# Transformer block with rotary sink attention, forgetting attention and gated convolutional feed-forward

A Trainium2 kernel in raw Bass, and a series of changes to it. Each change is traced through the code, then its result is given.

The kernel runs one transformer block on 256 tokens of width 2048, with one hand-written instruction stream per engine and semaphores between them. The sync queue loads weight tiles into a four-slot ring `raw`; Scalar rounds each tile into `hi`, Vector forms the remainder in `lo`, and the tensor engine multiplies with both parts, so `hi_done`, `lo_done` and `mm_done` count tiles. After a prologue (norm, gates, group-A keys and values) four quads of 16 tiles run, and the attention of quad j - 1 is finished inside quad j. Pool copies the per-quad key and value slices and fills `key_bias`, which overlays the tables `cos_t`, `sin_t`, `diag`, `tri_f` and `tri`. The output projection, the convolution-gated feed-forward and the final norm follow.

## The inputs

The reference program's inputs, by name, type and shape:

~~~text
x: float32 [1, 256, 2048]
norm_mix: float32 [1, 2048]
w_in: float32 [1, 2048, 4624]
sinks: float32 [1, 16]
b_f: float32 [1, 16]
w_o: float32 [1, 2048, 2048]
norm_ffn: float32 [1, 2048]
w_up: float32 [1, 2048, 11264]
conv_w: float32 [1, 3, 11264]
conv_b: float32 [1, 11264]
w_down: float32 [1, 5632, 2048]
norm_final: float32 [2048]
~~~

## The kernel

This version passes the check below. Parts that the changes do not touch are left out, as marked.

~~~python
import numpy as np
import concourse.bass as bass
from concourse import mybir
from contextlib import ExitStack
F32 = mybir.dt.float32
R32 = mybir.dt.float32r
ALU = mybir.AluOpType
ACT = mybir.ActivationFunctionType
AX = mybir.AxisListType
P = 128
D = 2048
S = 256
KB = D // P
MT = S // P
HD = 64
NKV = 4
NH = 16
F = 5632
FB = F // P
EPS = 1e-5
QSCALE = HD ** -0.5
COL_QA, COL_KA, COL_VA = 0, 1024, 1280
COL_QF, COL_KF, COL_VF, COL_F = 1536, 2560, 3584, 4608
RING = 4
WARM = 8
WARM_AGAIN = (6, 3)
LEAD = 3
TILE = 1024
VA_COLS = 256 + NH
SLOT = 4 * VA_COLS
QUADS = 4
UP_STEPS = FB // 2
QUAD_STEPS = 8
UP_DVE_STEPS = 8
GROUPS = D // 512
DOWN_TILES = FB // 2
T_KA = 4
T_QUAD = 8
QUAD_TILES = 16
T_WO = T_QUAD + QUADS * QUAD_TILES
PAIRS = KB // 2
T_UP = T_WO + GROUPS * PAIRS
UP_TILES = 8
T_DOWN = T_UP + UP_STEPS * UP_TILES
OUT_CUTS = (0, 512, 1024, 1536, D)
UP_SPLITS = [[], [4], [5], [6], [], [8], [9], [10]]
LAST = RING
T_END = T_DOWN + GROUPS * DOWN_TILES
WO_ORDER = [(0, 0), (0, 1), (0, 2), (0, 4), (0, 5), (0, 6), (1, 0), (1, 1), (0, 3), (0, 7),
            (1, 2), (1, 4), (1, 5), (1, 6), (1, 3), (1, 7)] + [(n, p) for n in (2, 3) for p in range(PAIRS)]
WO_LAST = [max(s for s, (g, _) in enumerate(WO_ORDER) if g == n) for n in range(GROUPS)]
WO_FIRST = [min(s for s, (g, _) in enumerate(WO_ORDER) if g == n) for n in range(GROUPS)]
NEXT = QUAD_TILES
PE_SCORES = 13
SOFTMAX = 14
DVE_NORM_A = 15
ACT_EXP = {15: 0, NEXT: 1}
DVE_NORM = {NEXT: 0, NEXT + 1: 1}
TURN_A = NEXT + 1
TURN = {NEXT + 2: 0, NEXT + 3: 1}
PE_VALUES = NEXT + 4
EVACUATE = NEXT + 5
BIAS_SLOTS = [6, 9, 10, 11]
X_THEN = [3, 7, 11]
class Steps:
    def __init__(self, eng, sem):
        self.eng, self.sem, self.base, self.k, self.i, self.per = eng, sem, 0, 0, 0, 0
    def loop(self, i, first, per):
        self.base, self.k = self.base + self.k - first * per, 0
        self.i, self.per = i, per
    def end(self, passes_end):
        assert self.k == self.per, f"steps per pass: {self.k}"
        self.base, self.k, self.i, self.per = self.base + passes_end * self.per, 0, 0, 0
    def done(self, ins):
        ins.then_inc(self.sem, 1)
        self.k += 1
    def wait(self):
        self.eng.wait_ge(self.sem, self.i * self.per + (self.base + self.k))
class Sbuf:
    def __init__(self, nc):
        self.nc, self.cursor = nc, (nc.sbuf_base + 63) // 64 * 64
    def place(self, name, shape, dt=F32):
        t = self.nc.alloc_sbuf_tensor_at(name, shape, dt, offset=self.cursor)
        self.cursor += (4 * int(np.prod(shape[1:])) + 31) // 32 * 32
        return t
def program(nc, x, norm_mix, w_in, sinks, b_f, w_o, norm_ffn, w_up, conv_w, conv_b, w_down, norm_final,
            ident_c, tri_c, mask_b_c, cos_c, sin_c, out):
    ctx = ExitStack()
    with ctx:
        sbuf = Sbuf(nc)
        sb = sbuf.place
        def ps(name, shape):
            return ctx.enter_context(nc.psum_tensor(name, shape, F32))
        def sem(name):
            return ctx.enter_context(nc.semaphore(name))
# ... lines 96 to 137 left out
        stat_a = sb("stat_a", [P, 5, 8])
        stat_f = sb("stat_f", [P, 2, 3, 4])
        bf_b = sb("bf_b", [P, NH])
        key_bias_at = sbuf.cursor
        cos_t = sb("cos_t", [P, S])
        sin_t = sb("sin_t", [P, S])
        diag = sb("diag", [P, MT, P])
        tri_f = sb("tri_f", [P, S])
        tri = sb("tri", [P, S], R32)
        sbuf.cursor = key_bias_at
        key_bias = sb("key_bias", [P, NH, 384])
        assert key_bias_at <= region_end and sbuf.cursor <= nc.sbuf_usable_end
        sbuf.cursor = region_end
# ... lines 151 to 172 left out
        d_w = [sem(f"d_w{i}") for i in range(RING)]
        d_x = [sem(f"d_x{i}") for i in range(4)]
        d_bias = [sem(f"d_bias{i}") for i in range(4)]
        d_id, d_nrm, d_cnv, d_cst, d_tab, d_gf, d_out = (sem(n) for n in (
            "d_id", "d_nrm", "d_cnv", "d_cst", "d_tab", "d_gf", "d_out"))
        hi_done, lo_done, mm_done = sem("hi_done"), sem("lo_done"), sem("mm_done")
        act_step, dve_step, pool_step = sem("act_step"), sem("dve_step"), sem("pool_step")
        cst_t, cst_c = sem("cst_t"), sem("cst_c")
        x_t, xhi, xlo = sem("x_t"), sem("xhi"), sem("xlo")
        half_s, kq_s, evac_d, evac_a = sem("half_s"), sem("kq_s"), sem("evac_d"), sem("evac_a")
        ones_s = sem("ones_s")
        rms1_root, rms1_done, diag_done, rms1_ps, r1b_done = (sem(n) for n in (
            "rms1_root", "rms1_done", "diag_done", "rms1_ps", "r1b_done"))
        f_abs, f_ln, nlf_s, fcum_ps, fcum_s, nft_ps, nft_s, nft_out, bias_s = (sem(n) for n in (
            "f_abs", "f_ln", "nlf_s", "fcum_ps", "fcum_s", "nft_ps", "nft_s", "nft_out",
            "bias_s"))
        tri_s, kta_s, swap_s, krope_s, nsink_s, quad_s, fq_s = (sem(n) for n in (
# ... lines 190 to 199 left out
        nft_dram = nc.dram_tensor("nft_dram", (NH, S), F32).ap()
# ... lines 201 to 204 left out
        def narrow(t, slot):
            return t[:, slot, 0:TILE].rearrange("p (c n) -> p c n", c=4)
        def wide(t, slot):
            return t[:, slot, 0:TILE].rearrange("p (c n) -> p c n", c=2)
        def with_gates(t, slot):
            return t[:, slot].rearrange("p (c n) -> p c n", c=4)
# ... lines 211 to 232 left out
        def tap(j, b, n=1):
            return cst[:, bass.ds(32 + 88 * j + b, n)]
        block = ctx.enter_context(nc.Block())
        @block.sync
        def _(sp):
            def load_x(c):
                for m in range(MT):
                    sp.dma_start(nat[:, m, c * 512:(c + 1) * 512],
                                 x[0, m * P:(m + 1) * P, c * 512:(c + 1) * 512]).then_inc(d_x[c], 16)
            load_x(0)
            sp.dma_start(rows[0:KB, 0], norm_mix.rearrange("a (b p) -> (a b) p", p=P)).then_inc(d_nrm, 16)
            for c in range(4):
                if c == 1:
                    load_x(1)
                    load_x(2)
                if c == 2:
                    load_x(3)
                sp.dma_start(with_gates(raw, c)[:, :, 0:256], win[c][:, :, COL_VA:COL_VA + 256]).then_inc(d_w[c], 16)
                sp.dma_start(with_gates(raw, c)[:, :, 256:VA_COLS], win[c][:, :, COL_F:COL_F + NH]).then_inc(d_w[c], 16)
            def load(t, slot, dst, src):
                sp.wait_ge(lo_done, t - (RING - 1))
                sp.dma_start(dst, src).then_inc(d_w[slot], 16)
            def load_unit(t, w, col, kts=range(4)):
                for k, kt in enumerate(kts):
                    load(t + k, k, narrow(raw, k), w[kt][:, :, bass.ds(col, 256)])
            load_unit(T_KA, win, COL_KA, range(2))
            for dst, src in ((cos_t[:], cos_c), (sin_t[:], sin_c), (tri_f[:], tri_c), (mask_b[:], mask_b_c)):
                sp.dma_start(dst, src).then_inc(d_tab, 16)
            for k in range(2, 4):
                load(T_KA + k, k, narrow(raw, k), win[k][:, :, COL_KA:COL_KA + 256])
            with sp.Fori(0, QUADS) as j:
                for n, col in enumerate((COL_QA, COL_KF, COL_QF, COL_VF)):
                    load_unit(j * QUAD_TILES + (T_QUAD + 4 * n), win, j * 256 + col)
            for s, (n, pair) in enumerate(WO_ORDER):
                load(T_WO + s, s % RING, wide(raw, s % RING), wo[pair][:, :, n * 512:(n + 1) * 512])
            with sp.Fori(0, UP_STEPS) as i:
                load_unit(i * UP_TILES + T_UP, wup, i * 256)
                load_unit(i * UP_TILES + (T_UP + 4), wup, i * 256 + F)
            with sp.Fori(0, GROUPS // 2) as g:
                for k in range(2 * DOWN_TILES):
                    n, kt = divmod(k, DOWN_TILES)
                    load(g * (2 * DOWN_TILES) + (T_DOWN + k), k % RING, wide(raw, k % RING),
                         wdn[kt][:, :, bass.ds(g * 1024 + n * 512, 512)])
            for m in range(MT):
                for k in (1, 0, 2, 3):
                    if k == 0 and m == 1:
                        continue
                    if k == 0:
                        sp.wait_ge(fin_a, 1)
                    else:
                        sp.wait_ge(fin_d, 3 * m + k)
                    cols = slice(OUT_CUTS[k], OUT_CUTS[k + 1])
                    sp.dma_start(out[0, m * P:(m + 1) * P, cols], nat[:, m, cols]).then_inc(d_out, 16)
            sp.wait_ge(d_out, 128)
        @block.gpsimd
        def _(pool):
            pool.memset(ones[:], 1.0).then_inc(ones_s, 1)
            for j in range(3):
                pool.dma_start(rows[0:2 * FB, 1 + j], conv_w[0, j].rearrange("(b p) -> b p", p=P)).then_inc(d_cnv, 16)
            pool.dma_start(rows[0:2 * FB, 4], conv_b.rearrange("a (b p) -> (a b) p", p=P)).then_inc(d_cnv, 16)
            for dst, src in ((nsink[:, 0], sinks[0].partition_broadcast(P)), (nsink[:, 1], sinks[0].partition_broadcast(P)), (bf_b[:], b_f[0].partition_broadcast(P))):
                pool.dma_start(dst, src).then_inc(d_cst, 16)
            for c in range(4):
                pool.wait_ge(d_x[c], 32)
            pool.wait_ge(evac_a, 1)
            pool.wait_ge(va_s, 2)
            pool.wait_ge(nlf_s, 2)
            pool.wait_ge(fcum_s, 1)
            pool.wait_ge(nsink_s, 1)
            def copy_group_a(j):
                pool.tensor_copy(kq[:], kta[:, bass.ds(j, 1), :].rearrange("p a n -> p (a n)"))
                pool.tensor_copy(vq, va[:, :, bass.ds(j * HD, HD)])
                pool.tensor_copy(nsq[:].rearrange("p h g e -> p g e h"),
                                 nsink[:, :, bass.ds(j * 4, 4)].rearrange("p g (e h) -> p g e h", h=2)).then_inc(quad_s, 1)
            pool.tensor_copy(fq[:], fcum[:, :, 0:4]).then_inc(fq_s, 1)
            pool.wait_ge(nft_s, 1)
            pool.dma_start(nft_dram, nft[:]).then_inc(nft_out, 16)
            pool.wait_ge(nft_out, 16)
            for n in range(4):
                pool.dma_start(key_bias[:, 4 * n:4 * n + 4, P:384],
                               nft_dram[4 * n:4 * n + 4].partition_broadcast(P)).then_inc(d_bias[n], 16)
            pool.wait_ge(kta_s, 4)
            copy_group_a(0)
            with pool.Fori(1, QUADS) as j:
                pool.wait_ge(mixlo_s, j * 2)
                copy_group_a(j)
                pool.tensor_copy(fq[:], fcum[:, :, bass.ds(j * 4, 4)]).then_inc(fq_s, 1)
            pool.wait_ge(mm_done, T_DOWN)
            pool.dma_start(gfin[:], norm_final.partition_broadcast(P)).then_inc(d_gf, 16)
        @block.scalar
        def _(act):
            act.dma_start(ident[:], ident_c).then_inc(d_id, 16)
            act.dma_start(rows[KB:2 * KB, 0], norm_ffn.rearrange("a (b p) -> (a b) p", p=P)).then_inc(d_nrm, 16)
            st = Steps(act, act_step)
            def split_hi(t, slot):
                act.wait_ge(d_w[slot], (t - slot) * (16 // RING) + 32)
                if not (isinstance(t, int) and t < RING):
                    act.wait_ge(mm_done, t - (RING - 1))
                n = SLOT if isinstance(t, int) and t < T_KA else TILE
                act.activation(hi[:, slot, 0:n], raw[:, slot, 0:n], ACT.Copy).then_inc(hi_done, 1)
            act.wait_ge(cst_t, 1)
            act.activation(cst[:, 0:2 * KB], pj[:, 3, 0:2 * KB], ACT.Copy).then_inc(cst_c, 1)
            act.wait_ge(cst_c, 1)
            for c in range(KB):
# ... lines 337 to 339 left out
                if c in X_THEN:
                    split_hi(X_THEN.index(c), X_THEN.index(c))
            def rope_swap(scale):
                part = rope_a[:].rearrange("p a n -> p (a n)")
                for o in range(0, P, 32):
                    i = o ^ 32
                    ins = act.activation(swap[o:o + 32].rearrange("p a n -> p (a n)"), part[i:i + 32], ACT.Copy, scale=scale)
                ins.then_inc(swap_s, 1)
            def cross_half(pair, dst):
                act.activation(dst[:], pj[:, 2 * pair:2 * pair + 2, S:2 * S], ACT.Copy).then_inc(half_s, 1)
            def values(bank, dst):
                act.activation(dst[:, 0], bank[:, 0:S], ACT.Copy, scale=r1c[:, 0:1])
                act.activation(dst[:, 1], bank[:, S:2 * S], ACT.Copy, scale=r1c[:, 1:2]).then_inc(evac_a, 1)
            split_hi(3, 3)
            act.wait_ge(d_x[3], 32)
# ... lines 355 to 363 left out
            for s in range(4):
# ... lines 365 to 371 left out
                if s == 1:
                    act.wait_ge(evac_a, 1)
                    act.activation(va[0:64, 1], va[64:128, 0], ACT.Copy).then_inc(va_s, 1)
                    act.activation(va[64:128, 1], va[0:64, 2], ACT.Copy).then_inc(va_s, 1)
                    act.wait_ge(f_abs, 1)
                    st.done(act.activation(fg[:, 2], fg[:, 1], ACT.Exp, scale=-1.0))
                    st.wait()
                    act.activation(fg[:, 3], fg[:, 2], ACT.Ln, bias=1.0).then_inc(f_ln, 1)
                if s == 2:
                    act.wait_ge(rms1_ps, 1)
                    act.activation(r1b[:], sc_ps[:, 0, 0:S], ACT.Copy).then_inc(r1b_done, 1)
                if s == 3:
                    act.wait_ge(mm_done, T_KA + 4)
                    cross_half(1, rope_a)
                    act.wait_ge(fcum_ps, 1)
                    act.activation(fcum[:].rearrange("p a n -> p (a n)"), tr_ps[:, 0, 0:MT * NH], ACT.Copy,
                                   scale=-1.0).then_inc(fcum_s, 1)
            def attention(s, q):
                if s == SOFTMAX:
                    act.wait_ge(maxa_s, q + 1)
                    for i in range(8):
                        act.activation(prob_a[:, i], sc_a[:, i], ACT.Exp, bias=stat_a[:, 0, i:i + 1],
                                       accum_out=stat_a[:, 1, i:i + 1])
                    act.activation(stat_a[:, 3], stat_a[:, 2], ACT.Exp).then_inc(expa_s, 1)
                if s in ACT_EXP:
                    p = ACT_EXP[s]
                    act.wait_ge(negmax_s, q * 2 + (p + 1))
                    for t, (c0, c1) in enumerate(((0, 128), (128, 384))):
                        for h in range(2):
                            pr = prob_f[:, p, h, c0:c1]
                            ins = act.activation(pr, pr, ACT.Exp, bias=stat_f[:, p, 0, 2 * t + h:2 * t + h + 1],
                                                 accum_out=stat_f[:, p, 1, 2 * t + h:2 * t + h + 1])
                    ins.then_inc(exp_s, 1)
                if s == TURN_A:
                    act.wait_ge(pt_ps, q * 3 + 1)
                    act.activation(prob_t[:, 0:1024].rearrange("p (h n) -> p h n", h=2), tr_ps[:], ACT.Copy).then_inc(pt_s, 1)
                if s in TURN:
                    p = TURN[s]
                    act.wait_ge(pt_ps, q * 3 + (p + 2))
                    act.activation(turned_f[:, p], tr_ps[:, :, 0:384], ACT.Copy).then_inc(pt_s, 1)
                if s == EVACUATE:
                    for n, chunk in enumerate((0, 8)):
                        act.wait_ge(pv_s, q * 2 + (n + 1))
                        act.activation(mix_hi[:, bass.ds(q * 2 + chunk, 2), :].rearrange("p a n -> p (a n)"), tr_ps[:, n],
                                       ACT.Copy).then_inc(mixhi_s, 1)
            def quad(j, attend):
                for s in range(QUAD_TILES):
                    if s in (8, 12):
                        act.wait_ge(mm_done, j * QUAD_TILES + (T_QUAD + s))
                        if attend:
                            act.wait_ge(sf_s, j * 2)
                        if s == 8:
                            cross_half(1, kf)
                        else:
                            cross_half(0, qf)
                    split_hi(j * QUAD_TILES + (T_QUAD + s + LEAD), (s + LEAD) % RING)
                    if s == 4:
                        act.wait_ge(mm_done, j * QUAD_TILES + (T_QUAD + 4))
                        act.wait_ge(krope_s, j + 1)
                        cross_half(0, rope_a)
                    if s == 6:
                        act.wait_ge(evac_d, j * 3 + 2)
                        rope_swap(QSCALE)
                    if attend:
                        attention(s + NEXT, j - 1)
                    elif s == 0:
                        act.wait_ge(evac_d, 1)
                        rope_swap(1.0)
                    elif s == 2:
                        act.wait_ge(krope_s, 1)
                        for h in range(2):
                            for e in range(2):
                                act.activation(kta[h * 64:h * 64 + 64, e::2, :], qa[e * 64:e * 64 + 64],
                                               ACT.Copy).then_inc(kta_s, 1)
                    elif s == 1:
                        act.wait_ge(nft_ps, 1)
                        act.activation(nft[:], sc_ps[0:NH, 1, 0:S], ACT.Copy).then_inc(nft_s, 1)
                        act.wait_ge(cst_t, 2)
                        act.activation(cst[:, 2 * KB:384], tr_ps[:, 1, 128:480], ACT.Copy).then_inc(cst_c, 1)
                    elif s == 3:
                        act.activation(small[:, 24:25], eps, ACT.Exp)
                    attention(s, j)
                    if s == 15:
                        act.wait_ge(mm_done, j * QUAD_TILES + (T_QUAD + 16))
                        values(pj[:, 2], vf)
# ... lines 457 to 459 left out
            def y_squares(n):
                if n > 0:
                    act.wait_ge(ysq_s, MT * n)
                for m in range(MT):
                    act.wait_ge(y_s, 2 * n + m + 1)
                    act.activation(ysq[:, m], nat[:, m, n * 512:(n + 1) * 512], ACT.Square,
                                   accum_out=ss2[:, m, n:n + 1]).then_inc(ysq_s, 1)
            def y_hi(n):
                for b in range(4):
                    k = 4 * n + b
                    if b % 2 == 0:
                        act.wait_ge(yt_ps, 2 * n + b // 2 + 1)
                    act.activation(act_hi[:, k], yt_banks[b // 2][:, (b % 2) * S:(b % 2 + 1) * S], ACT.Copy,
                                   scale=g2[:, k:k + 1]).then_inc(yhi_s, 1)
# ... lines 474 to 480 left out
            def up_step(i, first):
                for s in range(UP_TILES):
# ... lines 483 to 489 left out
                    if first and s == 3:
                        act.wait_ge(r2_ps, 1)
                        act.activation(r2b[:], pj[:, 2, 0:S], ACT.Copy).then_inc(r2b_s, 1)
                    if s in (3, 7):
                        v = s // 4
                        act.wait_ge(mm_done, i * UP_TILES + (T_UP + s + 1))
                        for b in range(2):
                            act.activation(up_r[:, b], up_banks[v][b][:, S:2 * S], ACT.Copy).then_inc(upr_s, 1)
                        split_hi(i * UP_TILES + (T_UP + s + RING), s % RING)
                        for b in range(2):
# ... lines 500 to 507 left out
                    if s == 7:
                        for b in range(2):
                            act.wait_ge(gated_s, i * 2 + (b + 1))
                            act.activation(g_hi[:, bass.ds(i * 2 + b, 1), :].rearrange("p a n -> p (a n)"), silu[:, b],
                                           ACT.Copy).then_inc(ghi_s, 1)
            up_step(0, True)
            with act.Fori(1, UP_STEPS) as i:
# ... lines 515 to 543 left out
        def _(dve):
            st = Steps(dve, dve_step)
            def split_lo(t, slot):
                dve.wait_ge(hi_done, t + 1)
                n = SLOT if isinstance(t, int) and t < T_KA else TILE
                dve.tensor_tensor(lo[:, slot, 0:n], raw[:, slot, 0:n], hi[:, slot, 0:n].bitcast(F32),
                                  ALU.subtract).then_inc(lo_done, 1)
# ... lines 551 to 570 left out
            split_lo(6, 2)
            dve.wait_ge(d_tab, 64)
            dve.tensor_copy(tri[:], tri_f[:]).then_inc(tri_s, 1)
            def join_halves(pair, dst, n):
                dve.wait_ge(half_s, n)
                dve.tensor_tensor(dst[:], dst[:], pj[:, 2 * pair:2 * pair + 2, 0:S], ALU.add).then_inc(evac_d, 1)
                dve.wait_ge(evac_d, n)
            def rope(dst, scale):
                st.done(dve.scalar_tensor_tensor(rope_a[:], rope_a[:], scale,
                                                 cos_r[:].unsqueeze(1).broadcast_to([P, 2, S]), ALU.mult, ALU.mult))
                st.done(dve.tensor_tensor(swap[:], swap[:], sin_r[:].unsqueeze(1).broadcast_to([P, 2, S]), ALU.mult))
                st.wait()
                return dve.tensor_tensor(dst[:], rope_a[:], swap[:], ALU.add)
            for s in range(4):
                split_lo(T_KA + s + LEAD, (s + LEAD) % RING)
                if s == 1:
# ... lines 587 to 590 left out
                    st.wait()
                    dve.scalar_tensor_tensor(fg[:, 1], fg[:, 0], -1.0, fg[:, 0], ALU.mult, ALU.max).then_inc(f_abs, 1)
                    st.done(dve.tensor_scalar(fg[:, 4], fg[:, 0], 0.0, None, ALU.min))
                    dve.wait_ge(f_ln, 1)
                    st.wait()
                    st.done(dve.tensor_tensor(fg[:, 5], fg[:, 3], fg[:, 4], ALU.subtract))
                    st.wait()
                    dve.tensor_copy(nlf_hi[:], fg[:, 5]).then_inc(nlf_s, 1)
                    dve.wait_ge(nlf_s, 1)
                    dve.tensor_tensor(nlf_lo[:], fg[:, 5], nlf_hi[:].bitcast(F32), ALU.subtract).then_inc(nlf_s, 1)
                if s == 2:
                    dve.wait_ge(r1b_done, 1)
                    st.done(dve.tensor_tensor(cos_r[:], cos_t[:], r1b[:], ALU.mult))
                    st.done(dve.tensor_tensor(sin_r[:], sin_t[:], r1b[:], ALU.mult))
                    st.wait()
                if s == 3:
                    join_halves(1, rope_a, 1)
            def attention(s, q):
                if s == SOFTMAX:
                    dve.wait_ge(quad_s, q + 1)
                    dve.wait_ge(sa_s, q + 1)
                    nsv = nsq[:].rearrange("p h g e -> p (h g e)")
                    st.done(dve.tensor_reduce(stat_a[:, 0], sc_a, AX.X, ALU.max, negate=True))
                    st.wait()
                    st.done(dve.tensor_tensor(stat_a[:, 0], stat_a[:, 0], nsv, ALU.min))
                    st.wait()
                    dve.tensor_tensor(stat_a[:, 2], stat_a[:, 0], nsv, ALU.subtract).then_inc(maxa_s, 1)
                for p in range(2) if s == SOFTMAX else ():
                    dve.wait_ge(fq_s, q + 1)
                    dve.wait_ge(bias_s, 4)
                    dve.wait_ge(sf_s, q * 2 + (p + 1))
                    bias = key_bias[:, bass.ds(q * 4, 4), :]
                    for t, (c0, c1) in enumerate(((0, 128), (128, 384))):
                        for h in range(2):
                            i = 2 * p + h
                            ins = dve.scalar_tensor_tensor(prob_f[:, p, h, c0:c1], fox_banks[p][h][:, c0:c1],
                                                           fq[:, t, i:i + 1], bias[:, i, c0:c1], ALU.add, ALU.add)
                    ins.then_inc(read_s, 1)
                    dve.wait_ge(read_s, q * 2 + (p + 1))
                    for t, (c0, c1) in enumerate(((0, 128), (128, 384))):
                        ins = dve.tensor_reduce(stat_f[:, p, 0, 2 * t:2 * t + 2], prob_f[:, p, :, c0:c1], AX.X, ALU.max,
                                                negate=True)
                    ins.then_inc(negmax_s, 1)
                if s == DVE_NORM_A:
                    dve.wait_ge(expa_s, q + 1)
                    st.done(dve.tensor_tensor(stat_a[:, 1], stat_a[:, 1], stat_a[:, 3], ALU.add))
                    st.wait()
                    st.done(dve.reciprocal(stat_a[:, 4], stat_a[:, 1]))
                    st.wait()
                    dve.tensor_tensor(prob_a, prob_a, stat_a[:, 4].unsqueeze(2).broadcast_to([P, 8, P]),
                                      ALU.mult).then_inc(proba_s, 1)
                if s in DVE_NORM:
                    p = DVE_NORM[s]
                    dve.wait_ge(exp_s, q * 2 + (p + 1))
                    st.done(dve.reciprocal(stat_f[:, p, 2], stat_f[:, p, 1]))
                    st.wait()
                    for t, (c0, c1) in enumerate(((0, 128), (128, 384))):
                        pr = prob_f[:, p, :, c0:c1]
                        ins = dve.tensor_tensor(pr, pr, stat_f[:, p, 2, 2 * t:2 * t + 2].unsqueeze(2).broadcast_to([P, 2, c1 - c0]),
                                                ALU.mult)
                    ins.then_inc(prob_s, 1)
                if s == EVACUATE:
                    for n, chunk in enumerate((0, 8)):
                        dve.wait_ge(mixhi_s, q * 2 + (n + 1))
                        mh = mix_hi[:, bass.ds(q * 2 + chunk, 2), :].rearrange("p a n -> p (a n)").bitcast(F32)
                        dve.tensor_tensor(mix_lo[:, bass.ds(q * 2 + chunk, 2), :].rearrange("p a n -> p (a n)"), tr_ps[:, n], mh,
                                          ALU.subtract).then_inc(mixlo_s, 1)
            def quad(j, attend):
                for s in range(QUAD_TILES):
                    if s in (8, 12):
                        pair, dst, scale = (1, kf, 1.0) if s == 8 else (0, qf, QSCALE)
                        join_halves(pair, dst, j * 3 + (3 if s == 8 else 4))
                        dve.scalar_tensor_tensor(dst[:], dst[:], scale, r1b[:].unsqueeze(1).broadcast_to([P, 2, S]), ALU.mult,
                                                 ALU.mult).then_inc(kq_s, 1)
                    split_lo(j * QUAD_TILES + (T_QUAD + s + LEAD), (s + LEAD) % RING)
                    if s == 4:
                        join_halves(0, rope_a, j * 3 + 2)
                    if s == 1 and not attend:
                        dve.wait_ge(swap_s, 1)
                        rope(qa, 1.0).then_inc(krope_s, 1)
                    if s == 7:
                        if not attend:
                            dve.wait_ge(kta_s, 4)
                        dve.wait_ge(swap_s, j + 2)
                        rope(qa, QSCALE).then_inc(krope_s, 1)
                    if attend:
                        attention(s + NEXT, j - 1)
                    elif s == 3:
                        dve.wait_ge(nft_s, 1)
                        never = sc_ps[0:64, :, 0:256].rearrange("p h (e n) -> p h e n", e=2)[:, :, :, 64:128]
                        dve.memset(never, -1e30).then_inc(never_s, 1)
                    elif s in BIAS_SLOTS:
                        n = BIAS_SLOTS.index(s)
                        dve.wait_ge(d_bias[n], 16)
                        kb = key_bias[:, 4 * n:4 * n + 4, :]
                        mask = mask_b[:].unsqueeze(1).broadcast_to([P, 4, P])
                        dve.tensor_tensor(kb[:, :, 0:P], kb[:, :, P:2 * P], mask, ALU.add)
                        dve.tensor_tensor(kb[:, :, 2 * P:384], kb[:, :, 2 * P:384], mask, ALU.add).then_inc(bias_s, 1)
                    attention(s, j)
            quad(0, False)
            with dve.Fori(1, QUADS) as j:
                st.loop(j, 1, QUAD_STEPS)
                quad(j, True)
                st.end(QUADS)
            def make_y(n):
                for m in range(MT):
                    cols = nat[:, m, n * 512:(n + 1) * 512]
                    dve.tensor_tensor(cols, wo_banks[n % 2][m], cols, ALU.add).then_inc(y_s, 1)
            def y_lo(n):
                for b in range(4):
# ... lines 701 to 714 left out
            def up_step(i, first):
                if not first:
                    st.loop(i, 1, UP_DVE_STEPS)
                for s in range(UP_TILES):
                    for t in [LEAD] if first and s == 0 else UP_SPLITS[s]:
                        split_lo(i * UP_TILES + (T_UP + t), t % RING)
                    if first and s == 0:
                        y_lo(GROUPS - 1)
                        dve.wait_ge(ysq_s, MT * GROUPS)
                        dve.tensor_reduce(tot2, ss2, AX.X, ALU.add).then_inc(y2_tot, 1)
                    if first and s == 1:
                        st.done(dve.memset(ub[:, :, :, 0:2], 0.0))
# ... lines 727 to 732 left out
                    if s in (3, 7):
# ... lines 734 to 748 left out
                        for b in range(2):
                            if b == 0:
                                st.wait()
                            dve.scalar_tensor_tensor(conv_o[:, v, b], ub[:, v, b, 0:S], tap(0, i * 2 + (b + v * FB)),
                                                     conv_o[:, v, b], ALU.mult, ALU.add).then_inc(conv_s, 1)
                    if s == 7:
                        dve.wait_ge(silu_s, i + 1)
# ... lines 756 to 770 left out
            def make_z(n, tiles):
                bank = sc_ps if n % 2 == 0 else tr_ps
                for m in tiles:
                    dve.tensor_tensor(nat[:, m, n * 512:(n + 1) * 512], bank[:, m],
                                      nat[:, m, n * 512:(n + 1) * 512], ALU.add).then_inc(z_s, 1)
            def gain(n):
                dve.wait_ge(zsq_s, n + 1)
                for m in range(MT):
                    ins = dve.tensor_tensor(nat[:, m, n * 512:(n + 1) * 512], nat[:, m, n * 512:(n + 1) * 512],
                                            gfin[:, n * 512:(n + 1) * 512], ALU.mult)
                ins.then_inc(z_rms, 1)
            for t in range(GROUPS * DOWN_TILES):
# ... lines 783 to 792 left out
                if kt == 5 and n == 3:
                    dve.tensor_reduce(small[:, 26:28], ss3[:, :, 0:3], AX.X, ALU.add).then_inc(z_tot, 1)
                    dve.wait_ge(z_tot, 1)
                    dve.tensor_scalar(part3, small[:, 26:28], 1.0 / D, EPS, ALU.mult, ALU.add).then_inc(part_s, 1)
            for m in range(MT):
                dve.wait_ge(last_s, m + 1)
# ... lines 799 to 810 left out
        def _(pe):
            pe.wait_ge(ones_s, 1)
            def warm(count):
                for n in range(count):
                    pe.matmul(tr_ps[:, 0, 0:P], ones[:], ones[:], start=True, stop=True)
# ... lines 816 to 827 left out
            for pr in range(4):
                turn_x_pair(pr)
                if pr == 0:
                    pe.wait_ge(d_nrm, 32)
                    pe.transpose(pj[:, 3, 0:2 * KB], rows[0:2 * KB, 0, :], ident[0:2 * KB, 0:2 * KB]).then_inc(cst_t, 1)
                if pr in (1, 3):
                    warm(WARM_AGAIN[pr // 2])
            def mm3(dst, a_hi, a_lo, b_hi, b_lo, start=False):
                pe.matmul(dst, a_hi, b_hi, start=start, stop=False, skip_group_check=True)
                pe.matmul(dst, a_hi, b_lo, start=False, stop=False, skip_group_check=True)
                return pe.matmul(dst, a_lo, b_hi, start=False, stop=True, skip_group_check=True)
# ... lines 839 to 862 left out
            for kt in range(4):
                pe.wait_ge(lo_done, kt + 1)
                wh, wl = with_gates(hi, kt), with_gates(lo, kt)
                for c in range(4):
                    k = 4 * kt + c
                    pe.wait_ge(xlo, k + 1 if k else 4)
                    for m in range(MT):
                        ins = mm3(pj[:, m, 0:VA_COLS], act_hi[:, k, m * P:(m + 1) * P],
# ... lines 871 to 875 left out
            for kt in range(4):
                features(T_KA + kt, kt, 1, kt, kt == 0)
                if kt == 2:
                    pe.wait_ge(ones_s, 1)
                    pe.wait_ge(diag_done, 2)
                    for m in range(MT):
                        ins = pe.matmul(sc_ps[:, 0, m * P:(m + 1) * P], ones[:], diag[:, m], start=True, stop=True)
                    ins.then_inc(rms1_ps, 1)
                if kt == 3:
                    pe.wait_ge(nlf_s, 2)
                    pe.wait_ge(tri_s, 1)
                    for m in range(MT):
                        for k in range(m + 1):
                            t0 = 0 if k == m else P
                            for n, part in enumerate((nlf_hi, nlf_lo)):
                                ins = pe.matmul(tr_ps[:, 0, m * NH:(m + 1) * NH], tri[:, t0:t0 + P], part[:, k],
                                                start=m == 0 and k == 0 and n == 0, stop=True, skip_group_check=True)
                    ins.then_inc(fcum_ps, 1)
            def scores_ready(j, attend):
                pe.wait_ge(quad_s, j + 1)
                pe.wait_ge(krope_s, j + 2)
                pe.wait_ge(evac_d, j * 3 + 4)
                pe.wait_ge(kq_s, j * 2 + 2)
                if attend:
                    pe.wait_ge(expa_s, j)
                    pe.wait_ge(pt_s, j * 3)
                    pe.wait_ge(mixlo_s, j * 2)
                else:
                    pe.wait_ge(never_s, 1)
                    pe.wait_ge(cst_c, 2)
# ... lines 906 to 917 left out
            def scores_fox(p):
                for c0, q0, n in ((0, 0, 128), (128, 128, 256)):
                    for c in range(2):
                        for h in range(2):
                            half = slice(h * HD, (h + 1) * HD)
                            ins = pe.matmul(fox_banks[p][h][c * 64:c * 64 + 64, c0:c0 + n],
                                            qf[half, p, q0 + c * 64:q0 + c * 64 + 64], kf[half, p, 0:n], start=c0 == 0,
                                            stop=True, skip_group_check=True)
                ins.then_inc(sf_s, 1)
            def values_a(q):
                pe.wait_ge(pt_s, q * 3 + 3)
                for v, c0, c1, moving in ((0, 0, 2, lambda h: turned_a[:, h, :, :, 0:64]),
                                          (1, 2, 3, lambda h: turned_a[:, h, 1:2, :, 64:128]),
                                          (2, 3, 4, lambda h: turned_a[:, h, 0:1, :, 64:128])):
                    for h in range(2):
                        dst = tr_ps[h * HD:(h + 1) * HD, 0].rearrange("k (e c n) -> k c e n", e=2, c=4)[:, c0:c1]
                        ins = pe.matmul(dst, vq[:, v], moving(h), start=v == 0, stop=True, skip_group_check=True)
                ins.then_inc(pv_s, 1)
            def values_fox(q):
                pe.wait_ge(evac_a, q + 2)
                for p in range(2):
                    for k in range(2):
                        for h in range(2):
                            i = p * 2 + h
                            ins = pe.matmul(tr_ps[h * HD:(h + 1) * HD, 1, p * S + k * P:(p + 1) * S], vf[:, k, i * HD:(i + 1) * HD],
                                            turned_f[:, p, h, k * S:S + k * P], start=p == 0 and k == 0, stop=k == 1,
                                            skip_group_check=True)
                ins.then_inc(pv_s, 1)
            def attention(s, q):
                if s == TURN_A:
                    pe.wait_ge(proba_s, q + 1)
                    for i in range(8):
                        ins = pe.transpose(tr_ps[:, i // 4, i % 4 * P:(i % 4 + 1) * P], prob_a[:, i], ident[:])
                    ins.then_inc(pt_ps, 1)
                if s in TURN:
                    p = TURN[s]
                    pe.wait_ge(prob_s, q * 2 + (p + 1))
                    pe.wait_ge(pt_s, q * 3 + (p + 1))
                    for h in range(2):
                        for c in range(3):
                            ins = pe.transpose(tr_ps[:, h, c * P:(c + 1) * P], prob_f[:, p, h, c * P:(c + 1) * P], ident[:])
                    ins.then_inc(pt_ps, 1)
                if s == PE_VALUES:
                    values_a(q)
                    values_fox(q)
            def quad(j, attend):
                for s in range(QUAD_TILES):
                    n, kt = divmod(s, 4)
                    if kt == 0:
                        if n == 0:
                            if attend:
                                pe.wait_ge(evac_d, j * 3 + 1)
                                pe.wait_ge(read_s, j * 2)
                            else:
                                pe.wait_ge(evac_a, 1)
                        if n == 1:
                            if attend:
                                pe.wait_ge(evac_a, j + 1)
                            else:
                                pe.wait_ge(evac_d, 1)
                        if n == 2:
                            pe.wait_ge(evac_d, j * 3 + 2)
                        if n == 3:
                            pe.wait_ge(evac_d, j * 3 + 3)
                    t = j * QUAD_TILES + (T_QUAD + s)
                    if n < 3:
                        features(t, kt, n % 2, kt, kt == 0)
                    else:
                        tokens(t, kt, pj[:, 2], kt, kt == 0, lambda: scores_ready(j, attend))
                    if attend:
                        attention(s + NEXT, j - 1)
                    elif s == 1:
                        for n, c0, c1 in ((0, 0, S), (1, P, S)):
                            ins = pe.matmul(sc_ps[0:NH, 1, c0:c1], fg[:, 5, n], tri_f[:, 0:c1 - c0], start=n == 0,
                                            stop=n == 1, skip_group_check=True)
                        ins.then_inc(nft_ps, 1)
                        pe.wait_ge(d_cnv, 64)
                        pe.wait_ge(fcum_s, 1)
                        for k in range(4):
                            ins = pe.transpose(tr_ps[:, 1, 128 + 88 * k:216 + 88 * k], rows[0:88, 1 + k, :], ident[0:88, 0:88])
                        ins.then_inc(cst_t, 1)
                    if s == PE_SCORES:
                        scores_a()
                        scores_fox(0)
                        scores_fox(1)
# ... lines 1003 to 1016 left out
            for s, (n, pair) in enumerate(WO_ORDER):
                if s == WO_FIRST[0]:
                    pe.wait_ge(expa_s, QUADS)
                if s == WO_FIRST[1]:
                    pe.wait_ge(evac_d, 3 * QUADS + 1)
                    pe.wait_ge(evac_a, QUADS + 1)
                if s in WO_FIRST[2:]:
# ... lines 1024 to 1096 left out
def constants():
# ... lines 1098 to 1102 left out
    q, k = np.arange(P)[:, None], np.arange(S)[None, :]
    def mask(valid):
        both = np.concatenate([valid(q, k[:, :P]), valid(q + P, k)], axis=1)
        return np.where(both, 0.0, -1e30).astype(np.float32)
# ... lines 1107 to 1113 left out
NAMES = ("x", "norm_mix", "w_in", "sinks", "b_f", "w_o", "norm_ffn", "w_up", "conv_w", "conv_b", "w_down", "norm_final")
def kernel(**inputs):
# ... lines 1116 to 1120 left out
    args = [nc.dram_tensor(name, a.shape, mybir.dt.from_np(a.dtype), kind="ExternalInput").ap()
            for name, a in arrays.items()]
    result = nc.dram_tensor("result", (1, S, D), F32, kind="ExternalOutput").ap()
# ... lines 1124 to 1126 left out
~~~

## The check

Each version is built for the chip and then run in the instruction-level simulator with its race detector on. The run must end, and the outputs must be finite and agree with the reference within bounds. A version can fail by a data race (a PSUM bank conflict among them), a semaphore race, a deadlock, NaN or inf, wrong values, a read of memory that it has not written, or a refusal by the build. The simulator fills memory that was never written with NaN and refuses most reads of bytes that still belong to an earlier tile.

## Change 1, to the kernel above

~~~diff
--- before.py
+++ after.py
@@ -60,7 +60,6 @@
 TURN = {NEXT + 2: 0, NEXT + 3: 1}
 PE_VALUES = NEXT + 4
 EVACUATE = NEXT + 5
-BIAS_SLOTS = [6, 9, 10, 11]
 X_THEN = [3, 7, 11]
 class Steps:
     def __init__(self, eng, sem):
@@ -141,6 +140,7 @@
         key_bias_at = sbuf.cursor
         cos_t = sb("cos_t", [P, S])
         sin_t = sb("sin_t", [P, S])
+        rope_b = sb("rope_b", [P, 2, S])
         diag = sb("diag", [P, MT, P])
         tri_f = sb("tri_f", [P, S])
         tri = sb("tri", [P, S], R32)
@@ -294,6 +294,7 @@
                 pool.dma_start(dst, src).then_inc(d_cst, 16)
             for c in range(4):
                 pool.wait_ge(d_x[c], 32)
+            pool.wait_ge(kta_s, 4)
             pool.wait_ge(evac_a, 1)
             pool.wait_ge(va_s, 2)
             pool.wait_ge(nlf_s, 2)
@@ -304,6 +305,7 @@
                 pool.tensor_copy(vq, va[:, :, bass.ds(j * HD, HD)])
                 pool.tensor_copy(nsq[:].rearrange("p h g e -> p g e h"),
                                  nsink[:, :, bass.ds(j * 4, 4)].rearrange("p g (e h) -> p g e h", h=2)).then_inc(quad_s, 1)
+            copy_group_a(0)
             pool.tensor_copy(fq[:], fcum[:, :, 0:4]).then_inc(fq_s, 1)
             pool.wait_ge(nft_s, 1)
             pool.dma_start(nft_dram, nft[:]).then_inc(nft_out, 16)
@@ -311,8 +313,13 @@
             for n in range(4):
                 pool.dma_start(key_bias[:, 4 * n:4 * n + 4, P:384],
                                nft_dram[4 * n:4 * n + 4].partition_broadcast(P)).then_inc(d_bias[n], 16)
-            pool.wait_ge(kta_s, 4)
-            copy_group_a(0)
+            pool.wait_ge(d_tab, 64)
+            for n in range(4):
+                pool.wait_ge(d_bias[n], 16)
+                kb = key_bias[:, 4 * n:4 * n + 4, :]
+                mask = mask_b[:].unsqueeze(1).broadcast_to([P, 4, P])
+                pool.tensor_tensor(kb[:, :, 0:P], kb[:, :, P:2 * P], mask, ALU.add)
+                pool.tensor_tensor(kb[:, :, 2 * P:384], kb[:, :, 2 * P:384], mask, ALU.add).then_inc(bias_s, 1)
             with pool.Fori(1, QUADS) as j:
                 pool.wait_ge(mixlo_s, j * 2)
                 copy_group_a(j)
@@ -386,6 +393,13 @@
                     act.wait_ge(fcum_ps, 1)
                     act.activation(fcum[:].rearrange("p a n -> p (a n)"), tr_ps[:, 0, 0:MT * NH], ACT.Copy,
                                    scale=-1.0).then_inc(fcum_s, 1)
+                    act.wait_ge(evac_d, 1)
+                    rope_swap(1.0)
+                    act.wait_ge(krope_s, 1)
+                    for h in range(2):
+                        for e in range(2):
+                            act.activation(kta[h * 64:h * 64 + 64, e::2, :], rope_b[e * 64:e * 64 + 64],
+                                           ACT.Copy).then_inc(kta_s, 1)
             def attention(s, q):
                 if s == SOFTMAX:
                     act.wait_ge(maxa_s, q + 1)
@@ -434,15 +448,6 @@
                         rope_swap(QSCALE)
                     if attend:
                         attention(s + NEXT, j - 1)
-                    elif s == 0:
-                        act.wait_ge(evac_d, 1)
-                        rope_swap(1.0)
-                    elif s == 2:
-                        act.wait_ge(krope_s, 1)
-                        for h in range(2):
-                            for e in range(2):
-                                act.activation(kta[h * 64:h * 64 + 64, e::2, :], qa[e * 64:e * 64 + 64],
-                                               ACT.Copy).then_inc(kta_s, 1)
                     elif s == 1:
                         act.wait_ge(nft_ps, 1)
                         act.activation(nft[:], sc_ps[0:NH, 1, 0:S], ACT.Copy).then_inc(nft_s, 1)
@@ -605,6 +610,8 @@
                     st.wait()
                 if s == 3:
                     join_halves(1, rope_a, 1)
+                    dve.wait_ge(swap_s, 1)
+                    rope(rope_b, 1.0).then_inc(krope_s, 1)
             def attention(s, q):
                 if s == SOFTMAX:
                     dve.wait_ge(quad_s, q + 1)
@@ -665,12 +672,7 @@
                     split_lo(j * QUAD_TILES + (T_QUAD + s + LEAD), (s + LEAD) % RING)
                     if s == 4:
                         join_halves(0, rope_a, j * 3 + 2)
-                    if s == 1 and not attend:
-                        dve.wait_ge(swap_s, 1)
-                        rope(qa, 1.0).then_inc(krope_s, 1)
                     if s == 7:
-                        if not attend:
-                            dve.wait_ge(kta_s, 4)
                         dve.wait_ge(swap_s, j + 2)
                         rope(qa, QSCALE).then_inc(krope_s, 1)
                     if attend:
@@ -679,13 +681,6 @@
                         dve.wait_ge(nft_s, 1)
                         never = sc_ps[0:64, :, 0:256].rearrange("p h (e n) -> p h e n", e=2)[:, :, :, 64:128]
                         dve.memset(never, -1e30).then_inc(never_s, 1)
-                    elif s in BIAS_SLOTS:
-                        n = BIAS_SLOTS.index(s)
-                        dve.wait_ge(d_bias[n], 16)
-                        kb = key_bias[:, 4 * n:4 * n + 4, :]
-                        mask = mask_b[:].unsqueeze(1).broadcast_to([P, 4, P])
-                        dve.tensor_tensor(kb[:, :, 0:P], kb[:, :, P:2 * P], mask, ALU.add)
-                        dve.tensor_tensor(kb[:, :, 2 * P:384], kb[:, :, 2 * P:384], mask, ALU.add).then_inc(bias_s, 1)
                     attention(s, j)
             quad(0, False)
             with dve.Fori(1, QUADS) as j:
@@ -934,6 +929,7 @@
                         ins = pe.matmul(dst, vq[:, v], moving(h), start=v == 0, stop=True, skip_group_check=True)
                 ins.then_inc(pv_s, 1)
             def values_fox(q):
+                pe.wait_ge(pt_s, q * 3 + 3)
                 pe.wait_ge(evac_a, q + 2)
                 for p in range(2):
                     for k in range(2):
~~~

The change moves the first key rotation, into a new buffer rope_b, and the kta copies ahead of the quads, and moves the mask additions on key_bias from Vector to Pool. Two things are to be checked: whether every read of rope_b ends before the DMAs into the overlapping key_bias begin, and whether the waits on evac_d, swap_s, krope_s and kta_s across the three engines form no cycle.

rope_b takes 2 * 256 * 4 = 2048 bytes behind cos_t and sin_t, inside the 24576 bytes that key_bias later covers. Vector writes it in `rope(rope_b, 1.0).then_inc(krope_s, 1)`. Scalar reads it in four copies, each with `.then_inc(kta_s, 1)`. Pool's `pool.wait_ge(kta_s, 4)` stands ahead of the key_bias DMAs, so all four reads have ended when they are issued.

Before the quads, `cross_half(1, rope_a)` raises half_s, Vector's join raises evac_d to 1, Scalar's `rope_swap(1.0)` raises swap_s to 1, Vector's rotation raises krope_s to 1, and Scalar's copies raise kta_s to 4. Each step waits for the one before it. None needs quad_s, fq_s, d_bias or bias_s, which Pool produces behind its kta_s wait. Later waits such as `dve.wait_ge(swap_s, j + 2)` keep their counts, since each moved increment still happens once.

Pool's mask additions follow d_tab at 64 and each `d_bias[n]` at 16. Their four bias_s increments meet Vector's `dve.wait_ge(bias_s, 4)`.

Verdict: it passes the check.

Result: the version passed the check.

## Change 2, on top of change 1

~~~diff
--- before.py
+++ after.py
@@ -920,7 +920,7 @@
                                             stop=True, skip_group_check=True)
                 ins.then_inc(sf_s, 1)
             def values_a(q):
-                pe.wait_ge(pt_s, q * 3 + 3)
+                pe.wait_ge(pt_s, q * 3 + 1)
                 for v, c0, c1, moving in ((0, 0, 2, lambda h: turned_a[:, h, :, :, 0:64]),
                                           (1, 2, 3, lambda h: turned_a[:, h, 1:2, :, 64:128]),
                                           (2, 3, 4, lambda h: turned_a[:, h, 0:1, :, 64:128])):
~~~

The change lowers the pt_s count that values_a waits for from q * 3 + 3 to q * 3 + 1. Two things are to be checked: whether Scalar's copies of tr_ps into turned_f have all finished reading bank 0 before values_a writes tr_ps[:, 0], and whether the data that values_a reads through turned_a is complete at the count q * 3 + 1.

For each q Scalar raises pt_s three times: after the TURN_A copy, after `turned_f[:, 0]` and after `turned_f[:, 1]`. Both turned_f copies read `tr_ps[:, :, 0:384]`, so each touches bank 0 as well as bank 1. Before the p = 1 transposes the tensor engine waits for pt_s at q * 3 + 2. Those transposes refill both banks and raise pt_ps to q * 3 + 3, which starts Scalar's last copy; only its end makes pt_s q * 3 + 3.

One step later comes values_a, whose wait for q * 3 + 1 is already met. `pe.wait_ge(evac_a, j + 1)` in between counts the vf copies of quad j - 1, older than that read. The first matmul writes `tr_ps[h * HD:(h + 1) * HD, 0]` with nothing ordering it against Scalar's read; values_fox waits for q * 3 + 3 only afterwards.

The input is sound: the group-A probabilities pass through the TURN_A copy, the first increment. The destination is not. The Trainium skill's PSUM page makes two engines in one bank and quadrant a collision, so this is a data race on tr_ps.

Verdict: it fails with a data race.

Result: the version failed with a data race.

~~~text
PsumBankConflict: PSUM bank conflict (core 0): Activation READ(tr_ps) and the earlier PE WRITE(tr_ps) both use PSUM bank 6, partitions 0-31, and nothing orders them: the earlier instruction is PE instruction #645 and engine Activation is only synchronized with PE instructions through #628. Two engines may not access one 2048-byte PSUM bank within the same 32-partition quadrant at the same time, reads included and whether or not their bytes overlap (here partitions 0-63 on PE and 0-127 on Activation): the bank is one single-ported RAM per partition and the hardware does not arbitrate. On trn2 the NEFF runs to completion and NRT reports TRAINIUM_NC_ERROR_TYPE_PSUM_COLLISION (NRT_EXEC_COMPLETED_WITH_ERR, code 1004), a colliding read can return corrupted data and a colliding Activation or DVE write is mostly dropped; measured for every pairing of a PE write, an Activation read or write and a DVE read or write in one block, clean across quadrants and across banks. Order the two with a semaphore wait, or put them on different banks. (neuron-cc's scheduler fences such pairs, in a pass concourse does not run; Tile serializes the accesses to each PSUM bank.)
[cut]
~~~

## Change 3, on top of change 1

~~~diff
--- before.py
+++ after.py
@@ -929,7 +929,6 @@
                         ins = pe.matmul(dst, vq[:, v], moving(h), start=v == 0, stop=True, skip_group_check=True)
                 ins.then_inc(pv_s, 1)
             def values_fox(q):
-                pe.wait_ge(pt_s, q * 3 + 3)
                 pe.wait_ge(evac_a, q + 2)
                 for p in range(2):
                     for k in range(2):
~~~

The change removes the wait on pt_s from the start of values_fox and leaves its wait on evac_a. Two things are to be checked: whether an earlier wait on the tensor engine covers pt_s q * 3 + 3 at every call of values_fox, and whether both turned_f and the old contents of tr_ps[:, 1] are finished with by Scalar before the matmuls of values_fox start.

In the PE_VALUES step `values_fox(q)` is called on the line after `values_a(q)`, with the same q. values_a opens with `pe.wait_ge(pt_s, q * 3 + 3)` on the same engine, and pt_s only grows. The tensor engine passes that wait before it issues any matmul of values_a, and so before values_fox. The removed wait asked for a count that had already been reached.

Scalar adds three to pt_s per q. The TURN_A copy reads all of tr_ps, and the two TURN copies read `tr_ps[:, :, 0:384]` into `turned_f[:, 0]` and `turned_f[:, 1]`. At q * 3 + 3 both halves of turned_f are written and all three reads of bank 1 have ended. values_a in between writes only index 0 of tr_ps, so it disturbs neither.

The remaining `pe.wait_ge(evac_a, q + 2)` covers the other operand. evac_a is 1 before the quads, and `values(pj[:, 2], vf)` adds one per quad, so q + 2 means that the vf of quad q is complete.

Verdict: it passes the check.

Result: the version passed the check.

## Change 4, to the kernel above

~~~diff
--- before.py
+++ after.py
@@ -881,16 +881,6 @@
                     for m in range(MT):
                         ins = pe.matmul(sc_ps[:, 0, m * P:(m + 1) * P], ones[:], diag[:, m], start=True, stop=True)
                     ins.then_inc(rms1_ps, 1)
-                if kt == 3:
-                    pe.wait_ge(nlf_s, 2)
-                    pe.wait_ge(tri_s, 1)
-                    for m in range(MT):
-                        for k in range(m + 1):
-                            t0 = 0 if k == m else P
-                            for n, part in enumerate((nlf_hi, nlf_lo)):
-                                ins = pe.matmul(tr_ps[:, 0, m * NH:(m + 1) * NH], tri[:, t0:t0 + P], part[:, k],
-                                                start=m == 0 and k == 0 and n == 0, stop=True, skip_group_check=True)
-                    ins.then_inc(fcum_ps, 1)
             def scores_ready(j, attend):
                 pe.wait_ge(quad_s, j + 1)
                 pe.wait_ge(krope_s, j + 2)
@@ -970,6 +960,7 @@
                                 pe.wait_ge(read_s, j * 2)
                             else:
                                 pe.wait_ge(evac_a, 1)
+                                pe.wait_ge(f_abs, 1)
                         if n == 1:
                             if attend:
                                 pe.wait_ge(evac_a, j + 1)
@@ -987,12 +978,20 @@
                     if attend:
                         attention(s + NEXT, j - 1)
                     elif s == 1:
+                        pe.wait_ge(nlf_s, 2)
+                        pe.wait_ge(tri_s, 1)
+                        for m in range(MT):
+                            for k in range(m + 1):
+                                t0 = 0 if k == m else P
+                                for n, part in enumerate((nlf_hi, nlf_lo)):
+                                    ins = pe.matmul(tr_ps[:, 0, m * NH:(m + 1) * NH], tri[:, t0:t0 + P], part[:, k],
+                                                    start=m == 0 and k == 0 and n == 0, stop=True, skip_group_check=True)
+                        ins.then_inc(fcum_ps, 1)
                         for n, c0, c1 in ((0, 0, S), (1, P, S)):
                             ins = pe.matmul(sc_ps[0:NH, 1, c0:c1], fg[:, 5, n], tri_f[:, 0:c1 - c0], start=n == 0,
                                             stop=n == 1, skip_group_check=True)
                         ins.then_inc(nft_ps, 1)
                         pe.wait_ge(d_cnv, 64)
-                        pe.wait_ge(fcum_s, 1)
                         for k in range(4):
                             ins = pe.transpose(tr_ps[:, 1, 128 + 88 * k:216 + 88 * k], rows[0:88, 1 + k, :], ident[0:88, 0:88])
                         ins.then_inc(cst_t, 1)
~~~

The change moves the fcum matmuls into step 1 of the first quad, adds a wait on f_abs before that quad's first tile, and drops a wait on fcum_s. Two things are to be checked: whether the tensor engine can reach the moved matmuls while Scalar waits for fcum_ps before its own quad, and whether f_abs at 1 orders Vector's reads of the gate columns in pj before features overwrites them.

Scalar's fcum_ps wait stands in the `if s == 3:` block ahead of its quads. Its first split below is tile T_QUAD + LEAD = 11, so the splits of tiles 0 to 10 stand above the wait. Vector takes tiles 8, 9 and 10 at s = 1, 2 and 3 of its loop. The tensor engine reaches the moved matmuls after evac_a at 1, which Scalar itself passed at s = 1, f_abs at 1, and tiles 8 and 9; then it needs nlf_s at 2 and tri_s at 1, both raised by Vector no later in its stream than s = 1. None of this needs Scalar past its wait, so fcum_ps is raised.

f_abs is raised by the instruction that takes `fg[:, 0]`, behind `st.wait()` for the steps that made it. The gate steps printed after it read fg, not pj. At f_abs 1 the gate columns have been consumed.

The dropped fcum_s wait guarded nothing shared: Scalar reads `tr_ps[:, 0, 0:MT * NH]`, while the transposes write `tr_ps[:, 1, 128 + 88 * k:216 + 88 * k]`, in the other bank.

Verdict: it passes the check.

Result: the version passed the check.

## Change 5, to the kernel above

~~~diff
--- before.py
+++ after.py
@@ -294,6 +294,7 @@
                 pool.dma_start(dst, src).then_inc(d_cst, 16)
             for c in range(4):
                 pool.wait_ge(d_x[c], 32)
+            pool.wait_ge(kta_s, 4)
             pool.wait_ge(evac_a, 1)
             pool.wait_ge(va_s, 2)
             pool.wait_ge(nlf_s, 2)
~~~

The change adds a wait for kta_s to reach 4 on Pool, ahead of its waits on evac_a and the later ones. Two things are to be checked: whether Scalar can make all four kta_s increments without anything that Pool issues after the new wait, and whether the later producers of quad_s, fq_s and d_bias still run without a cycle through the engines that wait on them.

Scalar raises kta_s four times at step 2 of quad 0, behind krope_s at 1. Vector raises krope_s at its step 1 after swap_s 1, which Scalar raises at step 0 after evac_d 1 from the join before the quads. Scalar's step 1 needs nft_ps 1 and cst_t 2 from the tensor engine's step 1, which needs fcum_s from Scalar and d_cnv at 64 from DMAs that Pool issues ahead of the new wait. The splits of tiles 11 to 13 ask mm_done for at most 10, reached by that same step. Nothing here needs what Pool issues afterwards.

Behind the new wait, nft_s comes from Scalar's step 1, before the kta copies, and Pool already waited for nsink_s ahead of all these products. Pool then raises fq_s, issues the key_bias DMAs and raises quad_s; its second kta_s wait is already met. The consumers come later: Vector waits for `d_bias[0]` at step 6, the tensor engine for quad_s no earlier than step 12, Vector for fq_s at step 14. kta_s needs nothing past step 2, so no circle forms.

Verdict: it passes the check.

Result: the version passed the check.

## Change 6, on top of change 3

~~~diff
--- before.py
+++ after.py
@@ -294,7 +294,6 @@
                 pool.dma_start(dst, src).then_inc(d_cst, 16)
             for c in range(4):
                 pool.wait_ge(d_x[c], 32)
-            pool.wait_ge(kta_s, 4)
             pool.wait_ge(evac_a, 1)
             pool.wait_ge(va_s, 2)
             pool.wait_ge(nlf_s, 2)
~~~

The change removes Pool's wait for kta_s to reach 4, which stood ahead of copy_group_a(0) and the key_bias DMAs. Two things are to be checked: whether Pool's remaining waits order all four of Scalar's writes to kta before copy_group_a(0) reads it into kq, and whether Scalar's reads of rope_b end before the DMAs into the overlapping key_bias start.

Before `copy_group_a(0)` Pool now waits for d_x, evac_a 1, va_s 2, nlf_s 2, fcum_s 1 and nsink_s 1. Scalar raises va_s at s = 1 of its pre-quad loop and fcum_s at s = 3. Directly below the fcum copy Scalar still has to wait for evac_d 1, run the four activations of `rope_swap(1.0)`, and wait for krope_s 1 while Vector runs the three instructions of `rope(rope_b, 1.0)`. Only then do its four copies write kta. So fcum_s reaches 1 while every row of kta is still unwritten, and none of Pool's waits counts a kta copy. Pool's `pool.tensor_copy(kq[:], kta[:, bass.ds(j, 1), :]...)` with j = 0 is free to read row 0 in that state, and it reads memory that was never written.

The key_bias DMAs stand behind `pool.wait_ge(nft_s, 1)`. Scalar raises nft_s at step 1 of quad 0, after the kta copies in its stream, and the Trainium skill's PSUM page states that Scalar's queue is strict FIFO. The reads of rope_b therefore end first, and this place holds.

Verdict: it reads memory that it has not written, or goes out of bounds.

Result: the version read memory that it had not written, or went out of bounds.

~~~text
RuntimeError: Attempt to read data for sbuf tensor kta_64 (id: 21) accessed memory that's uninitialized
~~~

## Change 7, on top of change 3

~~~diff
--- before.py
+++ after.py
@@ -610,8 +610,6 @@
                     st.wait()
                 if s == 3:
                     join_halves(1, rope_a, 1)
-                    dve.wait_ge(swap_s, 1)
-                    rope(rope_b, 1.0).then_inc(krope_s, 1)
             def attention(s, q):
                 if s == SOFTMAX:
                     dve.wait_ge(quad_s, q + 1)
~~~

The change removes from Vector's pre-quad loop the wait on swap_s and the rotation that writes rope_b and increments krope_s. Two things are to be checked: whether krope_s can still reach 1 while Scalar waits for it before the quads, and whether rope_b is written before Scalar copies it into kta.

After `join_halves(1, rope_a, 1)` Vector now leaves its pre-quad loop with krope_s at 0. The increment that remains is `rope(qa, QSCALE).then_inc(krope_s, 1)` at s = 7 of a quad. Scalar, still ahead of its quads, passes evac_d 1, raises swap_s to 1 and stops at `act.wait_ge(krope_s, 1)`.

Vector enters `quad(0, False)` and at s = 0 calls split_lo for tile T_QUAD + LEAD = 11, which waits for hi_done at 12. Scalar's split of tile 11 is the first of its own quad, below the krope_s wait, so hi_done stays at 11. The circle is closed: Scalar needs krope_s from Vector's step 7, and Vector at step 0 needs the twelfth hi_done from Scalar. Step 7 would in turn ask for swap_s 2, from Scalar's step 6.

The removed call was also what filled rope_b, so the copies into kta would read bytes that were never written. They stand behind the krope_s wait and are not issued; the deadlock is met first.

Verdict: it deadlocks.

Result: the version deadlocked.

~~~text
DeadlockException: Deadlock detected!
simulate(): machine quiescent with 48 timeline(s) still parked — deadlock:
  core 0 I-1981: parked on SemWait { wait: SyncWait { sync_type: semaphore, id: 119, ant_name: Some("hi_done"), wait_mode: sem_ge_imm, wait_value: Some(12), wait_reg: None }, receive_overhead_ns: 7 }
  core 0 I-1983: parked on DeviceAcquire { device: Engine { engine: DVE, component: WAIT_STAGE }, role: OTHER, parts: DeviceParts { mask: 65535, mode: 0 } }
  core 0 I-1985: parked on DeviceAcquire { device: Engine { engine: DVE, component: WAIT_STAGE }, role: OTHER, parts: DeviceParts { mask: 65535, mode: 0 } }
  core 0 I-1987: parked on DeviceAcquire { device: Engine { engine: DVE, component: WAIT_STAGE }, role: OTHER, parts: DeviceParts { mask: 65535, mode: 0 } }
[cut]
~~~
